# A change to a kernel

A Trainium2 kernel in Tile. Each change is traced through the code before it is run; then its result is given, and at the end why.

## The inputs

From the reference program:

~~~python
D_MODEL = 1024
BATCH = 1
SEQ = 512
DEPTH = 2
MEM_LEN = 256
N_MIXERS = 3
HEAD_DIM = 64
N_MIX_HEADS = 12
MIX_WIDTH = N_MIX_HEADS * HEAD_DIM
N_MEM_HEADS = 4
MEM_WIDTH = N_MEM_HEADS * HEAD_DIM
OUT_WIDTH = MIX_WIDTH + MEM_WIDTH
Q_BLOCK = 128
MLA_Q_RANK = 256
MLA_KV_RANK = 128
MLA_NOPE_DIM = 64
MLA_ROPE_DIM = 32
MLA_QK_DIM = MLA_NOPE_DIM + MLA_ROPE_DIM
MLA_V_DIM = 64
ROPE_THETA = 10000.0
MOBA_BLOCK = 256
MOBA_TOPK = 3
D_FF = 2816
CONV_WIDTH = 3
EPS = 1e-6
POS_OFFSET_MAX = 1024
FOX_IN = 3 * MIX_WIDTH + N_MIX_HEADS + MEM_WIDTH
MLA_IN = MLA_Q_RANK + MLA_KV_RANK + MLA_ROPE_DIM + MEM_WIDTH
MOBA_IN = 3 * MIX_WIDTH + MEM_WIDTH
DEPTH_2 = 1
ATTN_WIDTH = D_MODEL // 2
N_Q_HEADS = ATTN_WIDTH // HEAD_DIM
N_KV_HEADS = N_Q_HEADS // 4
Q_PER_KV = N_Q_HEADS // N_KV_HEADS
WINDOW = 128
BLOCK = 128
CONV_CH = D_MODEL // 4
CONV_WIDTH_2 = 31
MEM_WIDTH_2 = D_MODEL // 4
N_MEM_HEADS_2 = MEM_WIDTH_2 // HEAD_DIM
MIX_WIDTH_2 = ATTN_WIDTH + CONV_CH + MEM_WIDTH_2
def setup_inputs(seed=0):
    out = dict(first_inputs(seed))
    for name, value in second_inputs(seed + 1).items():
        if name != "x":
            out[name + "_2"] = value
    return out
def setup_inputs(seed=0):
    import zlib
    import numpy as np
    out = dict(_drawn_inputs(seed))
    spreads = {}
    factors = {'mem_norm': 8.0,
     'mem_q_gain': 8.0,
     'mem_k_gain': 8.0,
     'fox_q_gain': 4.802,
     'fox_k_gain': 4.248,
     'mla_qa_norm': 8.0,
     'mla_kva_norm': 5.012,
     'mla_q_gain': 8.0,
     'mla_k_gain': 8.0,
     'ffn_conv_b': 5.217,
     'g_ffn1_2': 3.58,
     'g_mix_2': 3.976,
     'g_q_2': 8.0,
     'g_k_2': 8.0,
     'sinks_2': 200.0,
     'b_dw_2': 33.816,
     'g_conv_ln_2': 30.685,
     'b_conv_ln_2': 64.0,
     'g_mem_2': 8.0,
     'g_mq_2': 8.0,
     'g_mk_2': 8.0,
     'g_ffn2_2': 3.858}
    for name, (base, spread) in spreads.items():
        noise = np.random.default_rng([zlib.crc32(name.encode()), seed]).standard_normal(out[name].shape)
        drawn = base * np.exp(spread * noise) if base else spread * noise
        out[name] = jnp.asarray(drawn.astype(out[name].dtype))
    for name, factor in factors.items():
        out[name] = (out[name] * factor).astype(out[name].dtype)
    return out
~~~

## The kernel

This version passes the check below. Parts that the changes do not touch are left out, as marked.

~~~python
import concourse.bass as bass
import concourse.tile as tile
from concourse import mybir
F = mybir.dt.float32
R = mybir.dt.float32r
BF = mybir.dt.bfloat16
I32 = mybir.dt.int32
AF = mybir.ActivationFunctionType
ALU = mybir.AluOpType
AX = mybir.AxisListType
P = 128
S = 512
NT = S // P
D = 1024
KT = D // P
# ... lines 16 to 24 left out
for _n in ("norm_mix0", "norm_ffn0", "norm_mix1", "norm_ffn1", "mem_norm",
           "g_ffn1", "g_mix", "g_mem", "g_ffn2"):
    _pc(_n, KT)
# ... lines 28 to 46 left out
_cc("sel64", 2)
# ... lines 48 to 50 left out
NRES = sum(v[1] for v in _CCOLS.values())
# ... lines 52 to 56 left out
def setup(tc, k, a, pools):
    nc = tc.nc
    k.nc, k.tc, k.a = nc, tc, a
    k.cp, k.wp, k.ps = pools
    k.par = k.cp.tile([P, NPAR], F, name="par")
    k.con = k.cp.tile([P, NRES], F, name="con")
    xt = [k.cp.tile([P, 2, S], F, name=f"xT{i}") for i in range(KT // 2)]
    k.xT2, k.xT = xt, [xt[i // 2][:, i % 2] for i in range(KT)]
    k.xH = [k.cp.tile([P, S], R, name=f"xgH{i}") for i in range(KT)]
    k.xL = [k.cp.tile([P, S], R, name=f"xgL{i}") for i in range(KT)]
# ... lines 67 to 75 left out
    k.memv = k.cp.tile([P, 2, 2, 4, 64], R, name="memv")
    k.wn = 0
    k.pool_weights = False
    nc.scalar.dma_start(k.par, a["par"])
    nc.vector.memset(k.eps, EPS)
    nc.vector.memset(k.one, 1.0)
# ... lines 82 to 97 stand in the diff
    return k.par[:, o + j:o + j + (n or w)]
def con(k, name):
    o, w = _CCOLS[name]
    return k.con[:, o:o + w]
def phase_con(k, pool, name):
    o, w = _CCOLS[name]
    t = pool.tile([P, w], F, tag="c_" + name, name="c_" + name, bufs=1)
    k.nc.scalar.dma_start(t, k.a["con"][:, o:o + w])
    return t
def weights(k, ap, nk, w=P, pool=None):
    nc = k.nc
    k.wn += 1
    raw = k.wp.tile([P, 1024], F, tag="wraw", name=f"wr{k.wn}", bufs=3)
    n = nk * w
    if pool is None:
        wh = k.wp.tile([P, 1024], R, tag="wh", name=f"wh{k.wn}", bufs=2)
        wl = k.wp.tile([P, 1024], R, tag="wl", name=f"wl{k.wn}", bufs=2)
    else:
        wh = pool.tile([P, n], R, name=f"wh{k.wn}")
# ... lines 117 to 119 left out
    eng = nc.gpsimd if k.pool_weights else nc.vector
# ... lines 121 to 126 left out
def fm_steps(k, ps, chunks, xh, xl, n=S):
    nc = k.nc
    tot = sum(c[1] for c in chunks)
    kk = 0
    for ap, nk in chunks:
        wh, wl = weights(k, ap, nk)
        for j in range(nk):
            s, e = kk == 0, kk == tot - 1
            nc.tensor.matmul(ps[:, :n], wh[:, j], xh[kk], start=s, stop=False)
            nc.tensor.matmul(ps[:, :n], wh[:, j], xl[kk], start=False, stop=False)
            nc.tensor.matmul(ps[:, :n], wl[:, j], xh[kk], start=False, stop=e)
            kk += 1
            yield 0.65
def fm(k, ps, chunks, xh, xl, n=S):
    run(fm_steps(k, ps, chunks, xh, xl, n))
# ... lines 142 to 147 stand in the diff
def take(gen, cost):
    while cost > 0:
        c = next(gen, None)
        if c is None:
            return
        cost -= c
        yield c
def merge(*streams):
    live = [[0.0, w, g] for g, w in streams if g is not None]
    while live:
        cur = min(live, key=lambda s: s[0] / s[1])
        try:
            cur[0] += next(cur[2]) or 0.3
        except StopIteration:
            live.remove(cur)
def psum(k, tag, name, shape=(P, S), dt=F):
    bufs = {"acc": 2, "st": 1, "sc": 2, "tp": 2, "av": 1}[tag]
    return k.ps.tile(list(shape), dt, tag=tag, name=name, bufs=bufs)
def tmp(k, pool, nm, dt=F):
    return pool.tile([P, S], dt, tag="t", name=nm, bufs=k.tb)
def rsqrt(k, pool, out, ms, nm, shape):
    nc = k.nc
    if shape[-1] > 64:
        y, z = (tmp(k, pool, nm + c)[:, :shape[-1]] for c in "yz")
    else:
        y, z = (pool.tile(list(shape), F, tag=f"rs{c}{shape[-1]}", name=nm + c, bufs=2) for c in "yz")
    np_ = shape[0]
    nc.scalar.activation(y, ms, AF.Ln, bias=k.eps[:np_])
    nc.scalar.activation(y, y, AF.Exp, scale=-0.5)
    nc.vector.scalar_tensor_tensor(z, y, -0.5, y, op0=ALU.mult, op1=ALU.mult)
    nc.vector.scalar_tensor_tensor(z, ms, EPS, z, op0=ALU.add, op1=ALU.mult)
    nc.vector.scalar_tensor_tensor(out, z, 1.5, y, op0=ALU.add, op1=ALU.mult)
class Norm:
# ... lines 181 to 187 stand in the diff
        nc.vector.scalar_tensor_tensor(k.xL[i], k.xT[i], g, k.xH[i].bitcast(F),
                                       op0=ALU.mult, op1=ALU.subtract)
        if i == 0:
            nc.scalar.activation(self.ss, k.xT[i], AF.Square)
# ... lines 192 to 198 stand in the diff
        nc.tensor.matmul(ps, con(k, "ones1024"), self.ss, start=True, stop=True)
        rsqrt(k, pool, k.rbc, ps, self.nm, [P, S])
        if tok:
            pt = psum(k, "st", self.nm + "rt", (P, NT, P))
            for t in range(NT):
                nc.tensor.transpose(pt[:, t, :], k.rbc[:, t * P:(t + 1) * P], k.ident)
            nc.vector.tensor_copy(k.rT, pt[:, :, 0])
            nc.vector.tensor_mul(k.r2T, k.rT, k.rT)
def residual(k, pool, w, chunks_of, xh, xl, half, norm, out=None):
    nc = k.nc
    for f in range(KT):
        ps = psum(k, "acc", f"{w}o{f}")
        fm(k, ps, chunks_of(f), xh, xl)
        if half:
            nc.vector.scalar_tensor_tensor(k.xT[f], ps, 0.5, k.xT[f], op0=ALU.mult, op1=ALU.add)
        else:
            nc.vector.tensor_add(k.xT[f], ps, k.xT[f])
        if norm is not None:
            norm.feed(f, pool)
        if out is not None:
            nc.scalar.dma_start(out[:, f, :], k.xT[f])
class Output:
    def __init__(self, k, pool, nm, w, order, oh, ol, early):
        self.k, self.pool, self.nm, self.w, self.order = k, pool, nm, w, order
        self.oh, self.ol, self.early = oh, ol, early
    def part(self, f, lo, hi):
        k = self.k
        ps = psum(k, "acc", f"{self.nm}{lo}_{f}")
        ks = self.order[lo:hi]
        yield from fm_steps(k, ps, [(self.w[f, :, lo:hi], hi - lo)],
                            [self.oh[j] for j in ks], [self.ol[j] for j in ks])
        k.nc.vector.tensor_add(k.xT[f], ps, k.xT[f])
    def first(self):
        for f in range(KT):
            yield from self.part(f, 0, self.early)
            yield 0.1
    def second(self, norm):
        for f in range(KT):
            run(self.part(f, self.early, KT))
            if norm is not None:
                norm.feed(f, self.pool)
# ... lines 240 to 243 left out
def ffn_conv(k, pool, l, up, down, norm, mid=None):
# ... lines 245 to 247 left out
    for i in range(FT):
        cv = []
        for h in range(2):
            f = h * FT + i
            ps = psum(k, "acc", f"u{l}_{f}")
            fm(k, ps, [(up[f], KT)], k.xH, k.xL)
            u = tmp(k, pool, f"us{l}_{f}")
            nc.vector.tensor_mul(u, ps, k.rbc)
            c = tmp(k, pool, f"cv{l}_{f}")
            cw = lambda t: par(k, f"cw{l}", 3 * f + t, 1)
            nc.scalar.activation(c, u, AF.Identity, bias=par(k, f"cb{l}", f, 1), scale=cw(2))
            nc.vector.scalar_tensor_tensor(c[:, 1:], u[:, :S - 1], cw(1), c[:, 1:],
                                           op0=ALU.mult, op1=ALU.add)
            nc.vector.scalar_tensor_tensor(c[:, 2:], u[:, :S - 2], cw(0), c[:, 2:],
                                           op0=ALU.mult, op1=ALU.add)
            cv.append(c)
# ... lines 264 to 266 left out
    if mid is not None:
        mid()
    residual(k, pool, f"d{l}", down_chunks(down), hH, hL, False, norm)
def swiglu(k, pool, l, gate, up, down, norm, out=None, mid=None):
# ... lines 271 to 273 left out
    for i in range(FT):
        pg = psum(k, "acc", f"g{l}_{i}")
        fm(k, pg, [(gate[i], KT)], k.xH, k.xL)
        g = tmp(k, pool, f"gs{l}_{i}")
# ... lines 278 to 280 left out
        pu = psum(k, "acc", f"u{l}_{i}")
        fm(k, pu, [(up[i], KT)], k.xH, k.xL)
        c = tmp(k, pool, f"hc{l}_{i}")
        nc.vector.tensor_mul(c, pu, g)
        split(k, hH[i], hL[i], c)
    if mid is not None:
        mid()
    residual(k, pool, f"d{l}", down_chunks(down), hH, hL, True, norm, out)
def scores(k, sc, qh, ql, kh, kl, last=True):
    nc = k.nc
    nc.tensor.matmul(sc, qh, kh, start=True, stop=False)
    nc.tensor.matmul(sc, qh, kl, start=False, stop=False)
    nc.tensor.matmul(sc, ql, kh, start=False, stop=last)
def mask(k, sc, m):
    k.nc.tensor.matmul(sc, k.identb, m, start=False, stop=True)
def halves(k, pool, av, o, row, nm):
    nc = k.nc
    oth = 64 - row
    t = tmp(k, pool, nm)
    nc.scalar.copy(t[row:row + 64], av[oth:oth + 64])
    nc.vector.tensor_add(o[row:row + 64], av[row:row + 64], t[row:row + 64])
def pv(k, av, vt, ph, pl, spans):
    nc = k.nc
    for n, (j, lo, hi) in enumerate(spans):
        nc.tensor.matmul(av[:, lo:hi], vt(j), ph(j, lo, hi), start=n == 0, stop=False)
        nc.tensor.matmul(av[:, lo:hi], vt(j), pl(j, lo, hi), start=False,
                         stop=n == len(spans) - 1)
class Causal:
    FRONT, BACK = 2.6, 2.6
    def __init__(self, k, pool, nm, qk, vt, o, row, extra=None, scale=None, done=None):
        self.k, self.pool, self.nm, self.qk, self.vt = k, pool, nm, qk, vt
        self.o, self.row, self.extra, self.scale, self.done = o, row, extra, scale, done
    def e_at(self, i):
        return i * (i + 1) // 2 * P
    def front(self):
        k, pool, nm, nc = self.k, self.pool, self.nm, self.k.nc
        qh, ql, kh, kl = self.qk()
        scale = self.scale() if self.scale else None
        self.e = pool.tile([P, k.ew * P], F, tag="e", name=nm + "e", bufs=2)
        for i in range(NT):
            n = (i + 1) * P
            sl = slice(i * P, n)
            sc = psum(k, "sc", f"{nm}s{i}")
            scores(k, sc[:, :n], qh[:, sl], ql[:, sl], kh[:, :n], kl[:, :n], last=False)
            if self.extra is not None:
                self.extra(sc[:, :n], sl, n)
            mask(k, sc[:, sl], k.causb)
            yield 0.1 + 0.17 * n / P
            sm = pool.tile([P, 4], F, tag="sm", name=f"{nm}m{i}", bufs=4)
            e = self.e[:, self.e_at(i):self.e_at(i) + n]
            nc.vector.tensor_reduce(sm[:, 0:1], sc[:, :n], axis=AX.X, op=ALU.max, negate=True)
            if scale is None:
                nc.scalar.activation(e, sc[:, :n], AF.Exp, bias=sm[:, 0:1], accum_out=sm[:, 1:2])
            else:
                rr = scale(i)
                nc.vector.tensor_mul(sm[:, 2:3], sm[:, 0:1], rr)
                nc.scalar.activation(e, sc[:, :n], AF.Exp, bias=sm[:, 2:3], scale=rr,
# ... lines 338 to 344 stand in the diff
        for hf in range(2):
            pth = pool.tile([P, NT, 256], R, tag="pth", name=f"{nm}ph{hf}", bufs=2)
            ptl = pool.tile([P, NT, 256], R, tag="ptl", name=f"{nm}pl{hf}", bufs=2)
            for i in (2 * hf, 2 * hf + 1):
                ol = slice((i % 2) * P, (i % 2 + 1) * P)
# ... lines 350 to 365 left out
def token_stats(k, st, sq, sel, start=True, stop=True, rows=P):
    for t in range(NT):
        k.nc.tensor.matmul(st[:, t, :], sq[:rows, t * P:(t + 1) * P], sel, start=start, stop=stop)
def rr_small(k, pool, st, n, nm, out):
    nc = k.nc
    v = pool.tile([P, NT, n], F, tag=f"v{n}", name=nm + "v", bufs=2)
    nc.vector.tensor_tensor(v, st, k.r2T.unsqueeze(2).broadcast_to([P, NT, n]), op=ALU.mult)
    rsqrt(k, pool, out, v, nm, [P, NT, n])
    nc.vector.tensor_tensor(out, out, k.rT.unsqueeze(2).broadcast_to([P, NT, n]), op=ALU.mult)
def bc_rows(k, pool, rr, nm, groups):
    nc = k.nc
    ng = groups.stop - groups.start
    ex = tmp(k, pool, nm + "ex").rearrange("p (t g f) -> p t g f", t=NT, g=ng)
    nc.scalar.copy(ex, rr[:, :, groups].unsqueeze(3).broadcast_to([P, NT, ng, P // ng]))
    ps = psum(k, "st", nm + "bc")
# ... lines 381 to 389 left out
        wh, wl = weights(k, ap, nk, ncol)
        for t, ps in enumerate(outs):
# ... lines 392 to 406 left out
def memory_kv(k, pool, m, memT, w_k, w_v, g, kn, v2, tiles):
    nc = k.nc
    xm, mh, ml = [], [], []
    while len(xm) < KT:
        i = len(xm)
        t = tiles(f"xm{m}_{i}", F)
        n = t.shape[1]
        nc.sync.dma_start(t, memT[:, i:i + n])
        th, tl = tiles(f"mh{m}_{i}", R), tiles(f"ml{m}_{i}", R)
        for j in range(n):
# ... lines 417 to 424 stand in the diff
        gi = par(k, g, i, 1)
        nc.scalar.activation(mh[i], xm[i], AF.Copy, scale=gi)
        nc.vector.scalar_tensor_tensor(ml[i], xm[i], gi, mh[i].bitcast(F),
                                       op0=ALU.mult, op1=ALU.subtract)
        if i == 0:
            nc.scalar.activation(ss, xm[i], AF.Square)
        else:
            q = tmp(k, pool, f"msq{m}_{i}")[:, :ML]
            nc.scalar.activation(q, xm[i], AF.Square)
            nc.gpsimd.tensor_add(ss, ss, q)
        yield 0.1
    ps = psum(k, "st", f"mms{m}")
    nc.tensor.matmul(ps[:, :ML], con(k, "ones1024"), ss, start=True, stop=True)
    rm = pool.tile([P, ML], F, tag="mrm", name=f"mr{m}", bufs=1)
    rsqrt(k, pool, rm, ps[:, :ML], f"mr{m}", [P, ML])
    yield 0.5
    pt = psum(k, "st", f"mrt{m}", (P, 2, P))
    for t in range(2):
        nc.tensor.transpose(pt[:, t, :], rm[:, t * P:(t + 1) * P], k.ident)
    rt = pool.tile([P, 2], F, tag="mrt", name=f"mrts{m}", bufs=1)
# ... lines 445 to 451 stand in the diff
        nc.vector.tensor_mul(u, pk[:, :ML], rm)
        q = tmp(k, pool, f"muq{m}_{t}")[:, :ML]
        nc.scalar.activation(q, u, AF.Square)
        yield 0.2
        p2 = psum(k, "st", f"mks{m}_{t}")
        nc.tensor.matmul(p2[:, :ML], blk, q, start=True, stop=True)
        rk = tmp(k, pool, f"mrk{m}_{t}")[:, :ML]
# ... lines 459 to 465 stand in the diff
    for t in range(2):
        vs = tmp(k, pool, f"mvs{m}_{t}")[:, :256]
        nc.scalar.activation(vs, pv_[:, t], AF.Copy, scale=rt[:, t:t + 1])
        v_split(k, pool, vs, v2[:, t], 2, f"mv{m}_{t}")
        yield 0.1
def gain_pair(k, pool, a, b, scale, nm):
    g = pool.tile([P, 1], F, tag="gp" + nm, name="gp" + nm, bufs=1)
    k.nc.vector.scalar_tensor_tensor(g, par(k, a), scale, par(k, b), op0=ALU.mult, op1=ALU.mult)
    return g
def scaled_split(k, hi, lo, src, g):
    nc = k.nc
    nc.scalar.activation(hi, src, AF.Copy, scale=g)
    nc.vector.scalar_tensor_tensor(lo, src, g, hi.bitcast(F), op0=ALU.mult, op1=ALU.subtract)
def memory_keys(k, pool, l, kn, g, bufs=2):
    h = pool.tile([P, 2, ML], R, tag="kh", name=f"mkh{l}", bufs=bufs)
    lo = pool.tile([P, 2, ML], R, tag="kl", name=f"mkl{l}", bufs=bufs)
    scaled_split(k, h, lo, kn, g)
    return h, lo
class TwoBlock:
    FRONT, BACK = 2.0, 1.8
    def softmax(self, pairs, blocks, msk=None):
        k, pool, nm, nc = self.k, self.pool, self.nm, self.k.nc
# ... lines 488 to 490 left out
        for u, (rows, rr, sink) in enumerate(pairs):
            sm = pool.tile([P, 12], F, tag="sm2", name=f"{nm}m{u}", bufs=4)
            sc = psum(k, "sc", f"{nm}s{u}", (P, 2, 256))[:, :, :n]
            for h, (qh, ql, kh, kl) in enumerate(rows):
                scores(k, sc[:, h], qh, ql, kh, kl, last=msk is None)
                if msk is not None:
                    mask(k, sc[:, h], msk)
                yield 0.4
            m = sm[:, 2:4]
            nc.vector.tensor_reduce(sm[:, 0:2], sc, axis=AX.X, op=ALU.max, negate=True)
            nc.vector.tensor_mul(m, sm[:, 0:2], rr)
            if sink is not None:
                nc.vector.tensor_tensor(m, m, sink[1], op=ALU.min)
            for h in range(2):
                nc.scalar.activation(ev[:, 2 * u + h, :n], sc[:, h], AF.Exp, bias=m[:, h:h + 1],
                                     scale=rr[:, h:h + 1], accum_out=sm[:, 4 + h:5 + h])
            yield 0.1
            if sink is not None:
                nc.vector.tensor_add(sm[:, 6:8], m, sink[0])
                nc.scalar.activation(sm[:, 6:8], sm[:, 6:8], AF.Exp)
                nc.vector.tensor_add(sm[:, 4:6], sm[:, 4:6], sm[:, 6:8])
# ... lines 512 to 518 stand in the diff
        for u in range(2):
            tp = psum(k, "tp", f"{nm}t{u}", (P, 2, 2, P))
            for h in range(2):
                for b in range(blocks):
                    nc.tensor.transpose(tp[:, h, b, :], ev[:, 2 * u + h, b * P:(b + 1) * P], k.ident)
            yield 0.44
            hi, lo = dst(u)
            nc.scalar.copy(hi, tp[:, :, :blocks, :])
            nc.vector.tensor_sub(lo, tp[:, :, :blocks, :], hi)
class MemQueries:
    def __init__(self, k, pool, l, proj, tiles=None):
# ... lines 530 to 560 stand in the diff
            r = slice(64 * h, 64 * h + 64)
            rows = [(qh[r, sl], ql[r, sl], kh[r, t], kl[r, t])
                    for sl in (slice(i * P, (i + 1) * P) for i in (i0, i0 + 1))]
            pairs.append((rows, rr[:, i0:i0 + 2, 2 * t + h], None))
        yield from self.softmax(pairs, 2)
    def back(self):
        k, pool, nm, nc, t = self.k, self.pool, self.nm, self.k.nc, self.t
        pth = pool.tile([P, 2, 2, 256], R, tag="pth", name=nm + "ph", bufs=2)
        ptl = pool.tile([P, 2, 2, 256], R, tag="ptl", name=nm + "pl", bufs=2)
        yield from self.turn(2, lambda u: [z[:, u].rearrange("p b (i q) -> p i b q", i=2)
# ... lines 571 to 578 left out
        x, y = tmp(k, pool, nm + "x")[:, :256], tmp(k, pool, nm + "y")[:, :256]
# ... lines 580 to 585 left out
def pipeline(jobs, background):
    for n in range(-1, len(jobs)):
        s = []
        if n >= 0:
            s.append((jobs[n].back(), jobs[n].BACK))
        if n + 1 < len(jobs):
            s.append((jobs[n + 1].front(), jobs[n + 1].FRONT))
        s += background.get(n, [])
        merge(*s)
def out_tiles(pool, l, n=KT):
# ... lines 596 to 599 left out
class Lazy:
    def __init__(self, pool, nm, bufs):
        self.pool, self.nm, self.bufs, self.t = pool, nm, bufs, {}
    def __setitem__(self, i, t):
        self.t[i] = t
    def __getitem__(self, i):
        if i not in self.t:
# ... lines 607 to 613 stand in the diff
    MV = pool.tile([P, 4, S], BF, name="foxmv")
    nc.gpsimd.memset(ST, 1.0)
    nc.gpsimd.memset(MV, 1.0)
    Vs = {}
    z = pool.tile([P, NT, NH], F, name="foxz")
    za = pool.tile([P, NT, NH], F, name="foxza")
    gk = gain_pair(k, pool, "fox_q", "fox_k", 0.125, "fox")
    def vgroup(g):
        ncol = 256 + (NH if g == 0 else 0)
        w = a["fox_v0"] if g == 0 else a["fox_v12"][g - 1]
        V = [pool.tile([P, 2, 4, 64], R, tag="r", name=f"foxv{g}_{t}", bufs=20) for t in range(NT)]
        Vs[g] = V
        if g == 0:
            outs = [psum(k, ("acc", "acc", "tp", "tp")[t], f"fv{g}_{t}")[:, :ncol]
                    for t in range(NT)]
            ks = (3, 3, 2)
        else:
            two = [psum(k, "acc", f"fv{g}_{t}", (P, 2, 256)) for t in range(2)]
            outs = [two[t // 2][:, t % 2] for t in range(NT)]
            ks = (4, 4)
        at = [sum(ks[:j]) for j in range(len(ks))]
        yield from v_tokens(k, k.xH, k.xL, [(w[:, j:j + n], n) for j, n in zip(at, ks)], outs, ncol,
                            share=1 if g == 0 else 2)
        for t, ps in enumerate(outs):
            vs = tmp(k, pool, f"fvs{g}_{t}")[:, :256]
            nc.scalar.activation(vs, ps[:, :256], AF.Copy, scale=k.rT[:, t:t + 1])
            v_split(k, pool, vs, V[t], 2, f"fv{g}_{t}")
            if g == 0:
                nc.vector.scalar_tensor_tensor(z[:, t], ps[:, 256:256 + NH], k.rT[:, t:t + 1],
                                               par(k, "b_f"), op0=ALU.mult, op1=ALU.add)
            yield 0.1
    def decay():
        nc.scalar.activation(za, z, AF.Abs)
        nc.scalar.activation(za, za, AF.Exp, scale=-1.0)
        nc.scalar.activation(za, za, AF.Ln, bias=k.one)
        nc.vector.scalar_tensor_tensor(z, z, 0.0, za, op0=ALU.min, op1=ALU.subtract)
        ps = psum(k, "st", "cum")
        tri = tmp(k, pool, "trif")
        nc.gpsimd.memset(tri, 1.0)
        nc.scalar.dma_start(tri[:, :P], a["con"][:, _CCOLS["tri"][0]:_CCOLS["tri"][0] + P])
        yield 0.1
        for s in range(NT):
            nc.tensor.matmul(ps[:NH, s * P:], z[:, s, :], tri[:, :S - s * P],
                             start=s == 0, stop=s == NT - 1)
            yield 0.6
        c = tmp(k, pool, "cumr")[:NH]
        cb = pool.tile([NH, 2, 3, S], BF, tag="pth", name="cumb", bufs=2)
        nc.vector.tensor_copy(c, ps[:NH])
        for j in range(3):
            nc.vector.tensor_copy(cb[:, 0, j], c)
            if j < 2:
                nc.vector.tensor_sub(c, c, cb[:, 0, j])
        nc.vector.tensor_scalar(cb[:, 1], cb[:, 0], -1.0, None, op0=ALU.mult)
        for b in range(3):
            for j in range(3):
                o = 32 * b + j
                nc.sync.dma_start(ST[o + 3:o + 4], cb[b::3, 0, j])
                nc.sync.dma_start(MV[o:o + 1], cb[b::3, 1, j])
    qk = {}
    def pair(p):
        st = psum(k, "st", f"fst{p}", (P, NT, 4))
        us = []
        for n, w in ((0, a["fox_k"]), (1, a["fox_q"])):
            ps = psum(k, "acc", f"fqk{p}_{n}")
            yield from fm_steps(k, ps, [(w[p], KT)], k.xH, k.xL)
            u = pool.tile([P, S], F, tag="uq", name=f"fu{p}_{n}", bufs=2)
            sq = tmp(k, pool, f"fsq{p}_{n}")
            nc.scalar.copy(u, ps)
            nc.scalar.activation(sq, ps, AF.Square)
            yield 0.1
            for tt in range(NT):
                nc.tensor.matmul(st[:, tt, 2 * n:2 * n + 2], sq[:, tt * P:(tt + 1) * P],
                                 con(k, "sel64"), start=True, stop=True)
            yield 0.9
            us.append(u)
        rr = pool.tile([P, NT, 4], F, tag="rr", name=f"frr{p}", bufs=2)
        rr_small(k, pool, st, 4, f"frr{p}", rr)
        hl = []
        for n in range(2):
            bc = bc_rows(k, pool, rr, f"fbc{p}_{n}", slice(2 * n, 2 * n + 2))
            if n == 0:
                nc.vector.scalar_tensor_tensor(us[n], bc, gk, us[n], op0=ALU.mult, op1=ALU.mult)
            else:
                nc.vector.tensor_mul(us[n], bc, us[n])
            t = "kq"[n]
            h = pool.tile([P, S], R, tag=t + "h", name=f"f{t}h{p}", bufs=2)
            lo = pool.tile([P, S], R, tag=t + "l", name=f"f{t}l{p}", bufs=2)
            split(k, h, lo, us[n])
            hl.append((h, lo))
            yield 0.5
        qk[p] = hl[1] + hl[0]
    def head(hd):
        p, h = divmod(hd, 2)
        r = slice(64 * h, 64 * h + 64)
        def extra(sc, sl, n):
            b = slice(32 * (hd % 3), 32 * (hd % 3) + 6)
            nc.tensor.matmul(sc, ST[b, hd // 3, sl], MV[b, hd // 3, :n], start=False, stop=False)
        def o():
            if h == 0:
                os_[p] = pool.tile([P, S], F, tag="o", name=f"fo{p}", bufs=1)
            return os_[p]
        return Causal(k, pool, f"f{hd}", lambda: [z[r] for z in qk[p]],
                      lambda j: Vs[p // 2][j][:, p % 2, 2 * h:2 * h + 2, :].rearrange("p a b -> p (a b)"),
# ... lines 717 to 747 stand in the diff
    f, ph = fr[:, col:col + 1], fr[:, col + 1:col + 2]
    inv = 0.15915494309189535
    magic = 12582912.0
    ang = tmp(k, pool, nm + "a")
    q = tmp(k, pool, nm + "q")
    nc.vector.tensor_scalar(ang, pos, f, None, op0=ALU.mult)
    nc.vector.tensor_scalar(q, ang, inv, ph, op0=ALU.mult, op1=ALU.add)
    nc.vector.tensor_scalar(q, q, magic, None, op0=ALU.add)
    nc.vector.tensor_scalar(q, q, magic, None, op0=ALU.subtract)
    for c in (6.28125, 0.0019350051879882812, 3.019915981956753e-07):
        nc.vector.scalar_tensor_tensor(ang, q, -c, ang, op0=ALU.mult, op1=ALU.add)
    pi2 = pool.tile([P, 1], F, tag="pi2", name=nm + "p", bufs=1)
    nc.vector.tensor_scalar(pi2, ph, 6.283185307179586, None, op0=ALU.mult)
# ... lines 761 to 763 left out
def load_pos(k, pool, ap, nm):
    nc = k.nc
    pi = tmp(k, pool, nm + "i", I32)
    pf = tmp(k, pool, nm + "f")
# ... lines 768 to 770 left out
def tables(k, pool, ph):
    m = ph == "mix2"
    pf = load_pos(k, pool, k.a["pos2" if m else "pos1"], ph + "p")
    for i in range(2):
        sin_table(k, pool, pf, 4 * m + 2 * i, f"{ph}t{i}", k.tab[i])
def logs(k):
    k.tc.keep_in_program_order(k.nc.scalar.preload_act_table_set("natural_log_exp_and_others"))
def mla(k, pool, a, norm):
# ... lines 779 to 781 left out
    gk = gain_pair(k, pool, "mla_q", "mla_k", 96.0 ** -0.5, "mla")
# ... lines 783 to 786 left out
    def proj(i, nm):
        ps = psum(k, "acc", nm)
        fm(k, ps, [(a["mla_in"][i], KT)], k.xH, k.xL)
        return ps
    ones128, ones256 = phase_con(k, pool, "ones128"), phase_con(k, pool, "ones256")
    def latent(tiles, ones, g, nm):
        ss = psum(k, "st", nm + "ss")
        for n, i in enumerate(tiles):
            ps = proj(i, f"lp{i}")
            lat[i] = pool.tile([P, S], F, tag="uq", name=f"lat{i}", bufs=2)
            nc.vector.tensor_mul(lat[i], ps, k.rbc)
            sq = tmp(k, pool, f"lsq{i}")
            nc.scalar.activation(sq, lat[i], AF.Square)
            nc.tensor.matmul(ss, ones, sq, start=n == 0, stop=n == len(tiles) - 1)
        rl = tmp(k, pool, nm + "rl")
        rsqrt(k, pool, rl, ss, nm, [P, S])
        for n, i in enumerate(tiles):
            nc.vector.scalar_tensor_tensor(lat[i], lat[i], par(k, g, n, 1), rl,
                                           op0=ALU.mult, op1=ALU.mult)
            split(k, latH[i], latL[i], lat[i])
    latent([2], ones128, "mla_kva", "kva")
    ps = proj(3, "krp")
    t1 = tmp(k, pool, "krt")
    nc.vector.tensor_mul(t1, ps, k.rbc)
    nc.vector.tensor_mul(t1, t1, tk)
    t2 = tmp(k, pool, "krt2")
    nc.vector.tensor_copy(t2[64:128], t1[0:64])
    nc.vector.tensor_add(kr[64:128], t1[64:128], t2[64:128])
    krq = tmp(k, pool, "krq")
# ... lines 816 to 818 left out
    st = psum(k, "st", "kst", (P, NT, 2))
    for tt in range(NT):
        nc.tensor.matmul(st[:, tt, :], krq[64:128, tt * P:(tt + 1) * P],
                         con(k, "one96")[64:128], start=True, stop=True)
    nc.vector.tensor_copy(kst, st)
    g1 = gain_pair(k, pool, "memq1", "memk1", 0.125, "m1")
    mem_keys = memory_keys(k, pool, 1, k.memk, g1)
    mq = MemQueries(k, pool, 1, lambda t, ps: fm_steps(k, ps, [(a["mla_in"][4 + t], KT)], k.xH, k.xL))
# ... lines 827 to 845 left out
    def keys(p):
        ps = psum(k, "acc", f"kup{p}")
# ... lines 848 to 853 left out
        sq = tmp(k, pool, f"ksq{p}")
# ... lines 855 to 867 left out
    def prep(h):
# ... lines 869 to 872 left out
        ps = psum(k, "acc", f"qup{h}")
# ... lines 874 to 884 left out
        sq = tmp(k, pool, f"lqs{h}")
        nc.scalar.activation(sq[:96], ps[:96], AF.Square)
        qh = pool.tile([P, S], R, tag="qh", name=f"lqh{h}", bufs=2)
        ql = pool.tile([P, S], R, tag="ql", name=f"lql{h}", bufs=2)
# ... lines 889 to 897 left out
        kh = pool.tile([P, S], R, tag="kh", name=f"lkh{h}", bufs=2)
        kl = pool.tile([P, S], R, tag="kl", name=f"lkl{h}", bufs=2)
        split(k, kh, kl, kt)
        sp = psum(k, "st", f"lst{h}", (P, NT, 2))
# ... lines 902 to 920 left out
    bg = {0: [(values(), 4.5)]}
# ... lines 922 to 924 left out
    o1 = out.first()
# ... lines 926 to 929 left out
class Window(TwoBlock):
    def __init__(self, k, pool, i, g, hl, rrs, kk, V, nsink, o):
        self.k, self.pool, self.nm, self.i, self.g = k, pool, f"w{i}_{g}", i, g
# ... lines 933 to 935 left out
    def front(self):
# ... lines 937 to 939 left out
        for h in range(2):
            r = slice(64 * h, 64 * h + 64)
            kh, kl = self.kk[int(h != g)]
# ... lines 943 to 949 left out
        k, pool, nm, nc, g, nb = self.k, self.pool, self.nm, self.k.nc, self.g, self.nb
# ... lines 951 to 969 left out
def mix2(k, pool, a, norm, mem):
# ... lines 971 to 977 left out
    def proj(i, ps):
        return fm_steps(k, ps, [(w_in[i], KT)], k.xH, k.xL)
    ys, us = {}, {}
    def glu(c):
        ps = psum(k, "acc", f"cg{c}")
# ... lines 983 to 986 left out
        nc.scalar.activation(g, g, AF.Exp, scale=-1.0)
# ... lines 988 to 990 left out
        ps = psum(k, "acc", f"ca{c}")
# ... lines 992 to 995 left out
    def taps(c):
        u = us[c]
        y = ys[c] = pool.tile([P, S], F, tag="cy", name=f"cy{c}", bufs=2)
        nc.scalar.activation(y, u, AF.Identity, bias=par(k, "b_dw", c, 1),
                             scale=par(k, "w_dw", 31 * c + 30, 1))
# ... lines 1001 to 1043 left out
    def wproj(i, gain, nm):
        ps = psum(k, "acc", nm)
        yield from proj(i, ps)
        u = pool.tile([P, S], F, tag="wu", name=nm + "u", bufs=1)
        nc.scalar.activation(u, ps, AF.Copy, scale=par(k, gain))
        sq = tmp(k, pool, nm + "q")
        nc.scalar.activation(sq, ps, AF.Square)
        yield 0.1
        st = psum(k, "st", nm + "st", (P, NT, 2))
        token_stats(k, st, sq, con(k, "sel64"))
        yield 0.9
        rr = pool.tile([P, NT, 2], F, name=nm + "rr")
# ... lines 1056 to 1058 left out
    def values():
        ps = psum(k, "acc", "wv")
# ... lines 1061 to 1068 left out
        vt = tmp(k, pool, "wvtok")
# ... lines 1070 to 1075 left out
    def keys():
        u, rr = yield from wproj(4, "swa_k", "wk")
        bc = bc_rows(k, pool, rr, "wbc", slice(0, 2))
        nc.vector.tensor_mul(u, bc, u)
        yield 0.45
        kk.append((yield from roped(u, "wk")))
        kk.append([ring(f"wks{n}") for n in range(2)])
# ... lines 1083 to 1085 left out
    def queries(j):
        u, rr = yield from wproj(j, "swa_q", f"wq{j}")
        nc.vector.tensor_scalar(rrs[:, :, :, j], rr, 0.125, None, op0=ALU.mult)
        hl.append((yield from roped(u, f"wq{j}")))
    nsink = pool.tile([P, 8], F, name="nsink")
    nc.vector.tensor_scalar(nsink, par(k, "sinks"), -1.0, None, op0=ALU.mult)
# ... lines 1092 to 1103 left out
    mq = MemQueries(k, pool, 2, lambda t, ps: proj(10 + t, ps), query_tiles)
    first = chain(glu(0), mq.steps())
    if mem is not None:
        merge((mem(pool, lambda nm, dt: ring(nm, dt).rearrange("p (a b) -> p a b", a=2)), 16.0),
              (first, 22.0))
    else:
        run(first)
    mkeys = memory_keys(k, pool, 2, k.memk, g2, 1)
    jobs = [MemHalf(k, pool, 2, t, hf, mq, mkeys, k.memv,
# ... lines 1113 to 1115 left out
    rest = chain(glu(1), values(), keys(), *[queries(j) for j in range(4)])
    conv = chain(taps(0), taps(1))
    out = Output(k, pool, "w2", a["w_out2"], OUT2_ORDER, oH, oL, 5)
    o1 = out.first()
    bg = {n: [(take(rest, 9.6), 9.6), (take(conv, 2.3), 2.3)] for n in range(-1, 7)}
    for n in range(3, 7):
        bg[n] = [(take(rest, 3.6 if n < 6 else 99), 3.6), (take(conv, 3.0), 3)]
    bg[7] = [(chain(conv, conv_norm()), 4.0)]
    for n in range(8, 12):
        bg[n] = [(take(o1, 6.6 if n < 11 else 99), 6.6)]
    pipeline(jobs, bg)
    out.second(norm)
PHASES = ("fox", "ffn0", "mla", "ffn1", "sw1", "mix2", "sw2")
GAINS = {"fox": "norm_mix0", "ffn0": "norm_ffn0", "mla": "norm_mix1", "ffn1": "norm_ffn1",
         "sw1": "g_ffn1", "mix2": "g_mix", "sw2": "g_ffn2"}
TEMPS = {"fox": 6, "ffn0": 8, "mla": 6, "ffn1": 8, "sw1": 8, "mix2": 6, "sw2": 8}
def body(tc, a, phases=PHASES):
    nc = tc.nc
    k = K()
    with tc.tile_pool(name="cp", bufs=1) as cp, tc.tile_pool(name="wp", bufs=1) as wp, \
            tc.tile_pool(name="ps", bufs=1, space=bass.MemoryType.PSUM) as ps:
        setup(tc, k, a, (cp, wp, ps))
        norm = None
        tabs = None
        for n, ph in enumerate(phases):
            last = n == len(phases) - 1
            out = a["out"] if last else None
            m = "2" if ph == "mix2" else ""
# ... lines 1144 to 1158 stand in the diff
            after = phases[n + 1] if not last else None
            if after in ("mla", "mix2") or (n == 0 and ph in ("mla", "mix2")):
                tabs = tc.tile_pool(name="tab" + ph, bufs=1, reuse_waits="tile")
# ... lines 1162 to 1183 stand in the diff
                    mla(k, pool, a, nxt)
                elif ph == "ffn1":
                    ffn_conv(k, pool, 1, a["up1"], a["down1"], nxt, mid)
                elif ph == "sw1":
                    swiglu(k, pool, 2, a["gate2"], a["upp2"], a["down2"], nxt, out, mid)
                elif ph == "mix2":
                    mix2(k, pool, a, nxt, mem)
                elif ph == "sw2":
                    swiglu(k, pool, 3, a["gate3"], a["upp3"], a["down3"], nxt, out, mid)
            if tabs is not None and ph in ("mla", "mix2"):
                tabs.__exit__(None, None, None)
                tabs = None
            norm = nxt
        if phases[-1] not in ("sw1", "sw2"):
            for i in range(KT):
                nc.sync.dma_start(a["out"][:, i, :], k.xT[i])
def _constants():
# ... lines 1201 to 1218 left out
    put("sel64", (r[:, None] // 64 == np.arange(2)[None, :]) / 64.0)
# ... lines 1220 to 1246 left out
def layout(i):
# ... lines 1248 to 1253 left out
    def tok(w):
# ... lines 1255 to 1259 left out
    o["memT"] = feat(i["mem"][0])
# ... lines 1261 to 1303 left out
    o["fox_mq"] = tiles(w[:, 2316:])
# ... lines 1305 to 1347 left out
~~~

## The check

Each version is built for the chip and then run in the instruction-level simulator with its race detector on. The run must end, and the outputs must be finite and agree with the reference within bounds. A version can fail by a data race, a semaphore race, a deadlock, NaN or inf, wrong values, a read of memory that it has not written, or a refusal by the build. The simulator fills memory that was never written with NaN and refuses most reads of bytes that still belong to an earlier tile. Tile gives a tile its slot at its first write; tiles of one tag take their slots in the order in which the code first writes them, while other ready work may be reordered; a deadlock over slots is found when the kernel is built.

## Change 1, to the kernel above

~~~diff
--- before.py
+++ after.py
@@ -82,16 +82,16 @@
     k.ident = con(k, "ident")
 def load_consts(k):
     k.nc.sync.dma_start(k.con, k.a["con"][:, :NRES])
-def load_masks(k):
+def load_masks(k, pool=None):
     nc = k.nc
     with k.tc.tile_pool(name="set", bufs=1, reuse_waits="tile") as sp:
-        msk = sp.tile([P, 3 * P], F, name="msk")
+        msk = sp.tile([P, 3 * P], F, name="msk") if pool is None else tmp(k, pool, "msk")[:, :3 * P]
         nc.sync.dma_start(msk, k.a["masks"])
         nc.vector.tensor_copy(k.causb, msk[:, 0:P])
         nc.vector.tensor_copy(k.bandb, msk[:, P:])
         nc.vector.tensor_copy(k.identb, k.ident)
-def load_x(k):
-    for i in range(KT // 2):
+def load_x(k, i=None):
+    for i in range(KT // 2) if i is None else [i]:
         k.nc.sync.dma_start(k.xT2[i], k.a["xT"][:, 2 * i:2 * i + 2, :])
 def par(k, name, j=0, n=None):
     o, w = _PCOLS[name]
@@ -142,6 +142,15 @@
 def run(steps):
     for _ in steps:
         pass
+def side(*streams):
+    live = list(streams)
+    while live:
+        for s in list(live):
+            c = next(s, None)
+            if c is None:
+                live.remove(s)
+            else:
+                yield c
 def chain(*streams):
     for s in streams:
         yield from s
@@ -181,7 +190,7 @@
     def __init__(self, k, g, nm):
         self.k, self.g, self.nm = k, g, nm
         self.ss = k.cp.tile([P, S], F, tag="ss", name=nm + "ss", bufs=1)
-    def feed(self, i, pool):
+    def feed(self, i, pool, adder=None):
         k, nc = self.k, self.k.nc
         g = par(k, self.g, i, 1)
         nc.scalar.activation(k.xH[i], k.xT[i], AF.Copy, scale=g)
@@ -192,7 +201,7 @@
         else:
             q = tmp(k, pool, f"{self.nm}sq{i}")
             nc.scalar.activation(q, k.xT[i], AF.Square)
-            nc.vector.tensor_add(self.ss, self.ss, q)
+            (adder or nc.vector).tensor_add(self.ss, self.ss, q)
     def finish(self, pool, tok=False):
         k, nc = self.k, self.k.nc
         ps = psum(k, "st", self.nm + "ms")
@@ -338,7 +347,10 @@
                                      accum_out=sm[:, 1:2])
             yield 0.1
             nc.vector.reciprocal(sm[:, 3:4], sm[:, 1:2])
-            nc.vector.tensor_scalar(e, e, sm[:, 3:4], None, op0=ALU.mult)
+            if k.act_norm:
+                nc.scalar.activation(e, e, AF.Copy, scale=sm[:, 3:4])
+            else:
+                nc.vector.tensor_scalar(e, e, sm[:, 3:4], None, op0=ALU.mult)
     def back(self):
         k, pool, nm, nc = self.k, self.pool, self.nm, self.k.nc
         av = psum(k, "av", nm + "av")
@@ -417,8 +429,6 @@
             xm.append(t[:, j])
             mh.append(th[:, j])
             ml.append(tl[:, j])
-    if m == 0:
-        load_consts(k)
     blk = phase_con(k, pool, "blk64")
     ss = tmp(k, pool, f"mss{m}")[:, :ML]
     for i in range(KT):
@@ -445,7 +455,7 @@
     nc.vector.tensor_copy(rt, pt[:, :, 0])
     yield 0.2
     for t in range(2):
-        pk = psum(k, "acc", f"mk{m}_{t}")
+        pk = psum(k, "sc", f"mk{m}_{t}")
         for c in fm_steps(k, pk, [(w_k[t], KT)], mh, ml, n=ML):
             yield c / 2
         u = tmp(k, pool, f"mu{m}_{t}")[:, :ML]
@@ -459,7 +469,7 @@
         rsqrt(k, pool, rk, p2[:, :ML], f"mrk{m}_{t}", [P, ML])
         nc.vector.tensor_mul(kn[:, t], u, rk)
         yield 0.5
-    pv_ = psum(k, "acc", f"mv{m}", (P, 2, 256))
+    pv_ = psum(k, "sc", f"mv{m}", (P, 2, 256))
     for c in v_tokens(k, mh, ml, [(w_v[:, 0:4], 4), (w_v[:, 4:8], 4)],
                       [pv_[:, t] for t in range(2)], 256, share=2):
         yield c
@@ -512,7 +522,10 @@
             nc.vector.reciprocal(sm[:, 8:10], sm[:, 4:6])
             for h in range(2):
                 e = ev[:, 2 * u + h, :n]
-                nc.vector.tensor_scalar(e, e, sm[:, 8 + h:9 + h], None, op0=ALU.mult)
+                if k.act_norm:
+                    nc.scalar.activation(e, e, AF.Copy, scale=sm[:, 8 + h:9 + h])
+                else:
+                    nc.vector.tensor_scalar(e, e, sm[:, 8 + h:9 + h], None, op0=ALU.mult)
     def turn(self, blocks, dst):
         k, nm, nc = self.k, self.nm, self.k.nc
         ev = self.e[:, :1024].rearrange("p (r n) -> p r n", r=4)
@@ -530,31 +543,40 @@
         self.k, self.pool, self.l, self.proj, self.qs = k, pool, l, proj, []
         self.tiles = tiles or (lambda t: [pool.tile([P, S], R, tag="q" + c, name=f"mq{c}{l}_{t}", bufs=2)
                                           for c in "hl"])
-    def steps(self):
+    def steps(self, along=None):
         k, pool, l, nc = self.k, self.pool, self.l, self.k.nc
-        st = psum(k, "st", f"mst{l}", (P, NT, 4))
+        self.rr = pool.tile([P, NT, 4], F, tag="mrr", name=f"mrr{l}", bufs=1)
+        both = None
+        if along is not None:
+            both = [psum(k, "acc", f"mq{l}_{t}") for t in range(2)]
+            yield from side(along, *[self.proj(t, both[t]) for t in range(2)])
         for t in range(2):
-            ps = psum(k, "acc", f"mq{l}_{t}")
-            yield from self.proj(t, ps)
+            if both is None:
+                ps = psum(k, "acc", f"mq{l}_{t}")
+                yield from self.proj(t, ps)
+            else:
+                ps = both[t]
             qh, ql = self.tiles(t)
             sq = tmp(k, pool, f"mqs{l}_{t}")
             nc.scalar.activation(sq, ps, AF.Square)
             split(k, qh, ql, ps)
+            self.qs.append((qh, ql, sq))
             yield 0.1
-            for tt in range(NT):
-                nc.tensor.matmul(st[:, tt, 2 * t:2 * t + 2], sq[:, tt * P:(tt + 1) * P],
-                                 con(k, "sel64"), start=True, stop=True)
-            self.qs.append((qh, ql))
-            yield 0.9
-        self.rr = pool.tile([P, NT, 4], F, tag="mrr", name=f"mrr{l}", bufs=1)
-        rr_small(k, pool, st, 4, f"mrr{l}", self.rr)
+            if along is None:
+                yield from self.scale(t)
+    def scale(self, t):
+        k, l = self.k, self.l
+        st = psum(k, "st", f"mst{l}_{t}", (P, NT, 2))
+        token_stats(k, st, self.qs[t][2], con(k, "sel64"))
+        rr_small(k, self.pool, st, 2, f"mrr{l}_{t}", self.rr[:, :, 2 * t:2 * t + 2])
+        yield 0.9
 class MemHalf(TwoBlock):
     def __init__(self, k, pool, l, t, hf, queries, keys, v2, oh, ol):
         self.k, self.pool, self.nm = k, pool, f"m{l}_{t}_{hf}"
         self.t, self.hf, self.queries, self.keys, self.v2, self.oh, self.ol = (
             t, hf, queries, keys, v2, oh, ol)
     def front(self):
-        t, (qh, ql), (kh, kl), rr = self.t, self.queries.qs[self.t], self.keys, self.queries.rr
+        t, (qh, ql, _), (kh, kl), rr = self.t, self.queries.qs[self.t], self.keys, self.queries.rr
         i0 = 2 * self.hf
         pairs = []
         for h in range(2):
@@ -607,7 +629,7 @@
             self.t[i] = self.pool.tile([P, S], R, tag="r", name=f"{self.nm}{i}",
                                        bufs=self.bufs)
         return self.t[i]
-def fox(k, pool, a, norm):
+def fox(k, pool, a, norm, mem, norm0, begin):
     nc = k.nc
     oH, oL = Lazy(pool, "oH0_", 20), Lazy(pool, "oL0_", 20)
     ST = pool.tile([P, 4, S], BF, name="foxst")
@@ -717,31 +739,31 @@
                       o, 64 * h, extra, None,
                       (lambda: split(k, oH[p], oL[p], os_[p])) if h else None)
     os_ = {}
+    mq = MemQueries(k, pool, 0, lambda t, ps: fm_steps(k, ps, [(a["fox_mq"][t], KT)], k.xH, k.xL))
+    if begin is None:
+        norm0.finish(pool, tok=True)
+        run(mq.steps())
+        first = vgroup(0)
+    else:
+        run(mq.steps(begin(pool)))
+        norm0.finish(pool, tok=True)
+        first = chain(mq.scale(0), mq.scale(1), vgroup(0))
+    merge((mem(pool, lambda nm, dt: pool.tile([P, S], dt, tag="r", name=nm, bufs=20)
+               .rearrange("p (a b) -> p a b", a=2)), 16.0), (first, 14.0))
     g0 = gain_pair(k, pool, "memq0", "memk0", 0.125, "m0")
-    mq = MemQueries(k, pool, 0, lambda t, ps: fm_steps(k, ps, [(a["fox_mq"][t], KT)], k.xH, k.xL))
-    run(mq.steps())
     keys = memory_keys(k, pool, 0, k.memk, g0)
     jobs = [MemHalf(k, pool, 0, t, hf, mq, keys, k.memv,
                     lambda t=t: oH[6 + t], lambda t=t: oL[6 + t])
             for t in range(2) for hf in range(2)] + [head(h) for h in range(NH)]
-    bg = FOXBG(vgroup, decay, pair)
     out = Output(k, pool, "w0", a["w_out0"], OUT_ORDER, oH, oL, 5)
     o1 = out.first()
-    for n in range(11, 16):
-        bg[n] = [(take(o1, 5.2 if n < 15 else 99), 5.2)]
+    more = chain(decay(), pair(0), pair(1), vgroup(1), pair(2), pair(3), vgroup(2), pair(4), pair(5))
+    bg = {n: [(take(more, FOXC if n < 11 else 99), FOXC)] for n in range(-1, 12)}
+    for n in range(12, 16):
+        bg[n] = [(take(o1, 6.6 if n < 15 else 99), 6.6)]
     pipeline(jobs, bg)
     out.second(norm)
-def FOXBG(vgroup, decay, pair):
-    bg = {}
-    bg[-1] = [(vgroup(0), 11.0)]
-    bg[0] = [(chain(decay(), pair(0)), 16.0)]
-    bg[3] = [(pair(1), 13.0)]
-    for p in range(2, 6):
-        n = 4 + 2 * p - 4
-        bg[n] = [(pair(p), 13.0)]
-        if p in (2, 4):
-            bg[n + 1] = [(vgroup(p // 2), 11.0)]
-    return bg
+FOXC = 9.0
 def sin_table(k, pool, pos, col, nm, out):
     nc = k.nc
     fr = con(k, "freq")
@@ -1144,15 +1166,17 @@
             def mem(pool, tiles, m=m):
                 return memory_kv(k, pool, int(m == "2"), a["memT" + m], a["mem_wk" + m],
                                  a["mem_wv" + m], "g_mem" if m else "mem_norm", k.memk, k.memv, tiles)
+            begin = None
             if n == 0:
-                if ph in ("fox", "mla"):
+                if ph == "mla":
                     k.tb = 7
                     logs(k)
+                    load_consts(k)
                     with tc.tile_pool(name="mem" + ph, bufs=1, reuse_waits="tile") as pool:
                         run(mem(pool, lambda nm, dt: pool.tile([P, 4, ML], dt, name=nm)))
                         load_x(k)
                         load_masks(k)
-                else:
+                elif ph != "fox":
                     load_consts(k)
                     load_x(k)
                     load_masks(k)
@@ -1162,22 +1186,37 @@
                 tp = tabs.__enter__()
                 k.tab = [tp.tile([P, S], F, name=f"tab{ph}{i}") for i in range(2)]
             k.tb = TEMPS[ph]
-            k.pool_weights = ph in ("mla", "mix2")
+            k.pool_weights = False
+            k.act_norm = ph in ("mla", "mix2")
             k.ew = 8 if ph == "mix2" else 10
             with tc.tile_pool(name="ph" + ph, bufs=1, reuse_waits="tile") as pool:
                 if n == 0:
                     norm = Norm(k, GAINS[ph], "n" + ph)
-                    for i in range(KT):
-                        norm.feed(i, pool)
+                    if ph == "fox":
+                        def begin(pool, norm=norm):
+                            load_x(k, 0)
+                            for i in range(KT):
+                                norm.feed(i, pool, nc.gpsimd)
+                                if i < 3:
+                                    load_x(k, i + 1)
+                                if i == 3:
+                                    load_consts(k)
+                                if i == 5:
+                                    load_masks(k, pool)
+                                yield 1.2
+                    else:
+                        for i in range(KT):
+                            norm.feed(i, pool)
                     if ph in ("mla", "mix2"):
                         tables(k, pool, ph)
                 if ph in ("fox", "mla", "mix2"):
                     logs(k)
-                norm.finish(pool, tok=ph in ("fox", "mla", "mix2"))
+                if ph != "fox":
+                    norm.finish(pool, tok=ph in ("mla", "mix2"))
                 nxt = None if last else Norm(k, GAINS[after], "n" + after)
                 mid = (lambda p=pool, f=after: tables(k, p, f)) if after in ("mla", "mix2") else None
                 if ph == "fox":
-                    fox(k, pool, a, nxt)
+                    fox(k, pool, a, nxt, mem, norm, begin)
                 elif ph == "ffn0":
                     ffn_conv(k, pool, 0, a["up0"], a["down0"], nxt, mid)
                 elif ph == "mla":
~~~

### Trace

1. The diff in order.
- `load_masks` can stage in a tag "t" slot, and `load_x` takes one index.
- `side` is a new round-robin.
- `feed` gets an `adder`.
- The softmax normalisation may run on ScalarE under `k.act_norm`.
- `memory_kv` drops `load_consts`; `mk` and `mv` move from PSUM tag "acc" to "sc".
- `MemQueries.steps` takes `along`, and its statistics move to `scale(t)`, tag "st", shape (P, NT, 2).
- `fox` now starts with feeding, the query projections, `finish`, then memory work merged with `vgroup(0)`.
- `FOXBG` becomes one chain `more`, taken 9.0 at a time.
- `body` loads constants and x in other places, sets `pool_weights` False, and defers `finish` for fox.

2. Do the x loads precede their readers? `load_x(k, 0)` writes xT[0] and xT[1]. Trip 0 feeds 0 and loads pair 1 (2, 3); trip 1 loads pair 2; trip 2 loads pair 3 (6, 7). Trip 6 reads xT[6], loaded at trip 2. `side` calls `along` first, so round j writes xH[j] and xL[j] before both projections use `xh[j]`. All eight are written for eight rounds.

3. Is `k.con` read before its load? It is written at trip 3. `feed` reads only `par`, loaded in `setup`. `load_masks` at trip 5 copies `k.ident`, after trip 3. `ones1024` is read in `finish`, `sel64` in `scale`, `causb` in the heads: all later. On the mla-first path `load_consts` stands before `mem`. The mask stage takes 384 of 512 columns; the empty "set" pool writes nothing. These reads have writers.

4. PSUM in the opening: the tags give 2+1+2+2+1 = 8 banks. `both` holds the two "acc" tiles, one per projection, so the interleaved accumulation groups lie in different banks. That matters, since the Trainium skill's PSUM page says a group's first matmul clears the written-bits of the whole bank. No other "acc" tile is wanted until both are evacuated by Square and `split`.

5. Weight slots in `side`: each projection has one chunk of KT, so `wh` and `wl` have two live tiles each, with bufs=2. In the later merge, `fm_steps` and `v_tokens` hold one chunk apiece by the printed loop heads. The largest `vgroup(0)` chunk is 3*268 = 804 elements of 1024.

6. Can "st" (one slot) be held crosswise in the merge? `scale` allocates, runs four matmuls, reads through `rr_small`, and only then yields. `memory_kv` reads `mms`, `mrt` and `mks` before yielding again. `vgroup(0)` takes acc, acc, tp, tp, while memory takes sc and st. No stream yields with an "st" tile still to be read, and the tags are otherwise disjoint.

7. `scale` values: `sel` has two columns and `st[:, t, :]` has two. Each is a single start=True matmul, so clearing bits loses no data. `rr[:, :, 2t:2t+2]` is filled for t=0 and 1 before `MemHalf.front` reads it. `r2T` and `rT` come from `norm0.finish`, called before the chain is run. With `along=None`, `scale(t)` runs inside `steps`, where the other phases have already finished their norm. Printed readers of `qs` unpack three entries.

8. Temporaries, tb=6: sq0 and sq1 stay live through `finish`, which adds y and z: four. In the merge `mss` and one q join the two sq tiles: four. Later u, rk, y and z are four, and vgroup leaves no `vs` live over a yield. `v_split`'s lines are left out.

9. `Norm` for the next phase is constructed before `norm0.finish`, and tag "ss" has one slot. Its first write is `feed(0)` in `out.second`, long after the `ones1024` matmul read the old ss. A slot is given at first write, so no tile overlaps another.

10. Is `more` far enough ahead? decay costs 2.5 and a pair 2*(5.2+1.0)+1.0 = 13.4; a vgroup is roughly 11, its exact cost being left out. Cumulative ends: pair0 15.9, pair1 29.3, vgroup1 about 40, pair2 54, pair3 67, vgroup2 78, pair4 92, pair5 105. After trip n at least 9(n+2) is done.
- Head 0's front is at n=3 and has pair0 from n=0.
- Head 4's front at n=7 has pair2 by about n=5; its back at n=8 has vgroup1.
- Head 8's front at n=11 has pair4 by n=9; its back at n=12 has vgroup2.
- Head 10's front at n=13 has pair5, since n=11 drains the rest.

No dictionary lookup comes early.

11. Tags kh/kl/qh/ql have two slots. pair1's kh is written at about 28.3, early in n=2, while job 3's front in that same trip still reads the memory keys. Does that close a cycle? Those score matmuls need sc, e and the query tiles; none comes from pair1. e needs job 1's back, traced in trip n=1, before pair1's `ex`. So the scores can go ahead and free the slot. pair3 (about 66.6, n=6, against head 3's front) and pair5 (n=10, against head 7's front) have the same shape. They stall but form no loop.

12. Tag "r", 20 slots: the opening holds 12 memory tiles plus 4 V. Around n=7, V0, V1 and V2 are 12, memory outputs 4, pair outputs 0 and 1 are 4: exactly 20. V0's last reader is head 3's back at n=7, and pair 2's output comes at n=9. "pth": `cumb` is written in n=-1, before any back. decay holds "st" over yields, but the chain is sequential and the printed job code uses sc, tp and av.

13. Output early part: five chunks starting at n=12. Memory outputs and pairs 0 to 2 are ready by n=9, pair 3 by n=11.

14. Engine legality: the GpSimd add touches ss and q, both SBUF. The ScalarE Copy with a [P,1] scale in SBUF is the form used elsewhere; here it runs in place on fp32. The Trainium skill's ScalarE page allows pointer scale operands; Square and Copy need no special table beyond fillers.

15. Space: the fox pool gains `c_blk64` (512 B), `mrm` (1024 B) and small v2/rs tiles, under 2 KiB. The total cannot be formed because allocations are left out. The large printed ones suggest a fairly full pool, so some risk of refusal remains.

16. Weighing: no fault was followed to an end. The riskiest new accesses are pair1's and pair3's kh/qh writes ahead of the last reads of the old tiles; they close because those score matmuls depend on nothing in the blocked pair. The remaining doubts are SBUF space and the left-out helpers. The forecast is that the version will pass.

Verdict before the run: it passes the check (chance of passing: 77 in 100).

### Result

The version passed the check.

## Why change 1 passed

A near version deadlocked:

~~~text
DeadlockException: Deadlock detected!
Tile nfoxms_229 (needed by I-230, InstMatmult from kernel.py::199) is waiting for a slot of tag 'st' of pool 'ps' (bufs=1); all of that tag's slots are held by mst0_118.
Tile fv0_0_376 (needed by I-386, InstMatmult from kernel.py::398) is waiting for a slot of tag 'acc' of pool 'ps' (bufs=2); all of that tag's slots are held by mk0_0_326, mq0_1_197.
Tile wh6_491 (needed by I-494, InstTensorCopy from kernel.py::119) is waiting for a slot of tag 'wh' of pool 'wp' (bufs=2); all of that tag's slots are held by wh4_381, wh5_427.
[cut]
~~~

From that version to this one (the hunks that bear on the fault; 4 others are left out):

~~~diff
--- before.py
+++ after.py
@@ -447,5 +456,5 @@
     yield 0.2
     for t in range(2):
-        pk = psum(k, "acc", f"mk{m}_{t}")
+        pk = psum(k, "sc", f"mk{m}_{t}")
         for c in fm_steps(k, pk, [(w_k[t], KT)], mh, ml, n=ML):
             yield c / 2
@@ -461,5 +470,5 @@
         nc.vector.tensor_mul(kn[:, t], u, rk)
         yield 0.5
-    pv_ = psum(k, "acc", f"mv{m}", (P, 2, 256))
+    pv_ = psum(k, "sc", f"mv{m}", (P, 2, 256))
     for c in v_tokens(k, mh, ml, [(w_v[:, 0:4], 4), (w_v[:, 4:8], 4)],
                       [pv_[:, t] for t in range(2)], 256, share=2):
@@ -535,22 +544,31 @@
         self.tiles = tiles or (lambda t: [pool.tile([P, S], R, tag="q" + c, name=f"mq{c}{l}_{t}", bufs=2)
                                           for c in "hl"])
-    def steps(self):
+    def steps(self, along=None):
         k, pool, l, nc = self.k, self.pool, self.l, self.k.nc
-        st = psum(k, "st", f"mst{l}", (P, NT, 4))
+        self.rr = pool.tile([P, NT, 4], F, tag="mrr", name=f"mrr{l}", bufs=1)
+        both = None
+        if along is not None:
+            both = [psum(k, "acc", f"mq{l}_{t}") for t in range(2)]
+            yield from side(along, *[self.proj(t, both[t]) for t in range(2)])
         for t in range(2):
-            ps = psum(k, "acc", f"mq{l}_{t}")
-            yield from self.proj(t, ps)
+            if both is None:
+                ps = psum(k, "acc", f"mq{l}_{t}")
+                yield from self.proj(t, ps)
+            else:
+                ps = both[t]
             qh, ql = self.tiles(t)
             sq = tmp(k, pool, f"mqs{l}_{t}")
             nc.scalar.activation(sq, ps, AF.Square)
             split(k, qh, ql, ps)
+            self.qs.append((qh, ql, sq))
             yield 0.1
-            for tt in range(NT):
-                nc.tensor.matmul(st[:, tt, 2 * t:2 * t + 2], sq[:, tt * P:(tt + 1) * P],
-                                 con(k, "sel64"), start=True, stop=True)
-            self.qs.append((qh, ql))
-            yield 0.9
-        self.rr = pool.tile([P, NT, 4], F, tag="mrr", name=f"mrr{l}", bufs=1)
-        rr_small(k, pool, st, 4, f"mrr{l}", self.rr)
+            if along is None:
+                yield from self.scale(t)
+    def scale(self, t):
+        k, l = self.k, self.l
+        st = psum(k, "st", f"mst{l}_{t}", (P, NT, 2))
+        token_stats(k, st, self.qs[t][2], con(k, "sel64"))
+        rr_small(k, self.pool, st, 2, f"mrr{l}_{t}", self.rr[:, :, 2 * t:2 * t + 2])
+        yield 0.9
 class MemHalf(TwoBlock):
     def __init__(self, k, pool, l, t, hf, queries, keys, v2, oh, ol):
@@ -723,11 +741,12 @@
     os_ = {}
     mq = MemQueries(k, pool, 0, lambda t, ps: fm_steps(k, ps, [(a["fox_mq"][t], KT)], k.xH, k.xL))
-    mqs = mq.steps()
-    first = chain(mqs, vgroup(0))
-    if begin is not None:
-        for _ in range(2):
-            load_x(k, _)
-        merge((begin(pool), 9.0), (take(mqs, 9.0), 9.0))
-    norm0.finish(pool, tok=True)
+    if begin is None:
+        norm0.finish(pool, tok=True)
+        run(mq.steps())
+        first = vgroup(0)
+    else:
+        run(mq.steps(begin(pool)))
+        norm0.finish(pool, tok=True)
+        first = chain(mq.scale(0), mq.scale(1), vgroup(0))
     merge((mem(pool, lambda nm, dt: pool.tile([P, S], dt, tag="r", name=nm, bufs=20)
                .rearrange("p (a b) -> p a b", a=2)), 16.0), (first, 14.0))
~~~

The easiest place to break was the single "st" bank, shared by the query statistics and `norm0.finish`. In this version `scale` creates its `mst` tile, fills it with `token_stats` and reads it in `rr_small` before its only `yield 0.9`. On fox's `begin` path `run(mq.steps(begin(pool)))` writes no "st" tile, and `norm0.finish(pool, tok=True)` stands before `mq.scale(0)`.

The near version took `mqs` for a cost of 9.0 before `finish`. The first projection costs 5.2, then 0.1 and 0.9, so the t=0 statistics had already written `mst0`. Its last reader, `rr_small`, multiplies by `k.r2T`, which only `finish` writes, and `finish` first needs "st" for `nfoxms`. That is the message's first line: `nfoxms_229` waits for the slot held by `mst0_118`.

The "acc" line names `mk0_0_326` and `mq0_1_197` as holders against `fv0_0_376`. It is likely a consequence, since `mk0_0` is drained with `rm`, whose statistics also need "st". This version moves `mk` and `mv` to "sc" and drains both query tiles before the merge. Whether the "acc" sharing alone would deadlock is not run.

The rule is in the check's text and the message: a slot goes at first write, and while all of a tag's slots are held the next tile waits. Tile found the cycle while building, so no program reached a chip.

The trace in hindsight. The forecast was right. Step 6 decides it, with step 7 supplying that `r2T` and `rT` come from `norm0.finish` before the chain runs. Step 6 argues about the merge; it does not spell out the cycle through `finish`, though steps 4 and 7 contain its pieces.

Recounts of 8 banks, 804 elements for `vgroup(0)`, pair cost 13.4 and 20 "r" slots hold.

The pass settles step 15's space doubt and step 8's left-out `v_split`. Step 10's vgroup cost and step 13's chunk order rested on left-out lines.

To carry over. When a generator is suspended before a norm's `finish`, check whether it already holds a single-slot PSUM tile whose last reader needs what `finish` writes. Create, fill and read such a tile after `finish`.
